# A change to a kernel

A Trainium2 kernel in raw Bass. Each change is traced through the code before it is run; then its result is given, and at the end why.

## The inputs

From the reference program:

~~~python
D_MODEL = 1024
BATCH = 1
SEQ = 512
DEPTH = 2
DEC_BATCH = 8
DEC_SEQ = 8
PAST_LEN = 1024
PAGE_SIZE = 128
HEAD_DIM = 64
N_HEADS_FOX = D_MODEL // (2 * HEAD_DIM)
N_HEADS_DIFF = D_MODEL // (4 * HEAD_DIM)
DIFF_VDIM = 2 * HEAD_DIM
FOX_WIDTH = N_HEADS_FOX * HEAD_DIM
DIFF_QK_WIDTH = N_HEADS_DIFF * 2 * HEAD_DIM
DIFF_V_WIDTH = N_HEADS_DIFF * DIFF_VDIM
L0_KV_WIDTH = FOX_WIDTH + DIFF_QK_WIDTH
N_HEADS_DSA = D_MODEL // HEAD_DIM
N_KV_DSA = N_HEADS_DSA // 4
IDX_HEADS = 4
IDX_DIM = 64
TOPK_MAX = 256
D_FF = ((8 * D_MODEL + 3 * 256 - 1) // (3 * 256)) * 256
ROPE_THETA = 10000.0
Q_BLOCK = 128
LAMBDA_INIT = 0.8 - 0.6 * math.exp(-0.3 * 0)
FORGET_BIAS_CENTER = 2.0
EPS = 1e-6
L0_WIDTHS = (FOX_WIDTH, FOX_WIDTH, FOX_WIDTH, N_HEADS_FOX, DIFF_QK_WIDTH, DIFF_QK_WIDTH, DIFF_V_WIDTH)
L1_WIDTHS = (N_HEADS_DSA * HEAD_DIM, N_KV_DSA * HEAD_DIM, N_KV_DSA * HEAD_DIM, IDX_HEADS * IDX_DIM, IDX_DIM, IDX_HEADS)
kernel_name = 'hybrid_fox_diff_dsa_step'
~~~

The reference program's inputs, by name, type and shape:

~~~text
x_prompt: float32 [1, 512, 1024]
x_sample: float32 [8, 8, 1024]
cache_l0_k: float32 [80, 128, 1024]
cache_l0_v: float32 [80, 128, 1024]
cache_l0_logf: float32 [80, 128, 8]
cache_l1_k: float32 [80, 128, 4, 64]
cache_l1_v: float32 [80, 128, 4, 64]
cache_l1_kidx: float32 [80, 128, 64]
page_table: int32 [8, 8]
attn_norm0: float32 [1024]
w_in0: float32 [1024, 3080]
b_f0: float32 [8]
qn_fox0: float32 [64]
kn_fox0: float32 [64]
qn_diff0: float32 [64]
kn_diff0: float32 [64]
lam_q1_0: float32 [64]
lam_k1_0: float32 [64]
lam_q2_0: float32 [64]
lam_k2_0: float32 [64]
subln0: float32 [128]
w_out0: float32 [1024, 1024]
ffn_norm0: float32 [1024]
w_gate0: float32 [1024, 2816]
w_up0: float32 [1024, 2816]
w_down0: float32 [2816, 1024]
attn_norm1: float32 [1024]
w_in1: float32 [1024, 1860]
qn_dsa1: float32 [64]
kn_dsa1: float32 [64]
w_out1: float32 [1024, 1024]
ffn_norm1: float32 [1024]
w_gate1: float32 [1024, 2816]
w_up1: float32 [1024, 2816]
w_down1: float32 [2816, 1024]
~~~

## The kernel

This version passes the check below. Parts that the changes do not touch are left out, as marked.

~~~python
from contextlib import ExitStack
import math
import numpy as np
import concourse.bass as bass
from concourse import mybir
P = 128
D_MODEL, SEQ, DEC_BATCH, DEC_SEQ = 1024, 512, 8, 8
PAST_LEN, PAGE_SIZE, HEAD_DIM = 1024, 128, 64
N_PAGES = PAST_LEN // PAGE_SIZE
SAMP = DEC_BATCH * DEC_SEQ
TOK = SEQ + SAMP
WIDE = TOK + SAMP
PT = SEQ // P
NT = PT + 1
KC = D_MODEL // P
# ... lines 16 to 18 left out
FOX = D_MODEL // (2 * HEAD_DIM)
DIFF = D_MODEL // (4 * HEAD_DIM)
# ... lines 21 to 23 left out
KEYS = PAST_LEN + DEC_SEQ
BANK = 512
# ... lines 26 to 38 left out
ds = bass.ds
def rows_of(t):
    return P if t < PT else SAMP
def bc(ap, axis, n):
    shape = list(ap.shape)
    shape.insert(axis, n)
    return ap.unsqueeze(axis).to_broadcast(shape)
def constant_table():
    cols, at = [], {}
    def put(name, a):
        a = np.asarray(a, np.float32)
        full = np.zeros((P, a.shape[1]), np.float32)
        full[:a.shape[0]] = a
        at[name] = (sum(c.shape[1] for c in cols), a.shape[1])
        cols.append(full)
    i = np.arange(P)
    put("ident", np.eye(P))
    put("causal", np.where(i[None, :] <= i[:, None], 0.0, NEG))
# ... lines 57 to 64 stand in the diff
    put("page_tri", (s[:, None] // N_PAGES == s[None, :] // N_PAGES) & (s[:, None] < s[None, :]))
    put("tok_tri", (s[:, None] // DEC_SEQ == s[None, :] // DEC_SEQ) & (s[:, None] <= s[None, :]))
    put("same_batch", s[:, None] // DEC_SEQ == s[None, :] // DEC_SEQ)
    second = (row_head >= FOX) & (row_head % 2 == 1)
    put("is_first", ~second[:, None])
    put("is_second", -second[:, None].astype(float))
# ... lines 71 to 80 left out
    return np.ascontiguousarray(np.concatenate(cols, axis=1)), at
CONST, CONST_AT = constant_table()
class Steps:
    def __init__(self, eng, sem, before=0):
        self.eng, self.sem, self.before, self.n = eng, sem, before, 0
    def ok(self, ins):
        self.n += 1
        return ins.then_inc(self.sem, 1)
    def wait(self):
        self.eng.wait_ge(self.sem, self.before + self.n)
class Kernel:
    pass
class Weights:
    SIZE = 4 * BANK
    def __init__(self, K, sem):
        self.K, self.tiles, self.issued, self.counts, self.landed = K, [], 0, [0, 0], []
# ... lines 97 to 104 left out
    def add(self, parts):
# ... lines 106 to 119 left out
    def hi(self, act, n, landed_more=0):
# ... lines 121 to 123 left out
    def lo(self, dve, n, count_more=0):
        if n < len(self.tiles):
            dve.wait_ge(self.split_hi, n + 1 + count_more)
            dve.tensor_tensor(self.K.w_lo[:, n % 2, :], self.K.w_raw[:, n % 2, :],
                              self.K.w_hi[:, n % 2, :].bitcast(F32), ALU.subtract).then_inc(self.split_lo, 1)
# ... lines 129 to 145 left out
def column_tile(w, k0, kn, c0, cn):
    def parts(slot):
# ... lines 148 to 150 left out
def paired_tile(w, g, c0, cn):
    def parts(slot):
# ... lines 153 to 157 left out
def gate_up_tile(wg, wu, c0):
    def parts(slot):
# ... lines 160 to 162 left out
class NormToFeatures:
    def __init__(self, nc, K, mem, gain, tag, rows_ready, banks):
        self.nc, self.K, self.gain, self.rows_ready, self.banks = nc, K, gain, rows_ready, banks
        names = ("squared", "mean_ok", "rstd_ok", "scaled", "turned", "out_act", "out_dve", "gain_in")
        self.S = {x: K.sem(f"{tag}_{x}") for x in names}
        sb = lambda name, shape: mem.enter_context(nc.sbuf_tensor(f"{tag}_{name}", shape, F32))
# ... lines 169 to 190 left out
    def root_of(self, pool, t):
        n = rows_of(t)
        pool.wait_ge(self.S["mean_ok"], t + 1)
        pool.tensor_tensor(self.rstd[0:n, t:t + 1], self.ms[0:n, t:t + 1], self.K.c("minus_half")[0:n, 0:1],
                           ALU.pow).then_inc(self.S["rstd_ok"], 1)
    def scale(self, dve, t):
        n = rows_of(t)
        self.rows_ready(dve, t)
        dve.wait_ge(self.S["rstd_ok"], t + 1)
        if t >= 2:
            dve.wait_ge(self.S["turned"], 2 * (t - 1))
# ... lines 202 to 206 left out
    def turn(self, pe, t):
        n = rows_of(t)
        pe.wait_ge(self.S["scaled"], t + 1)
        for half in range(2):
# ... lines 211 to 217 left out
            ins.then_inc(self.S["turned"], 1)
    def pieces(self, t):
        n = rows_of(t)
        for half in range(2):
            u = 2 * t + half
            src = self.bank(u).rearrange("p (c n) -> p c n", n=P)[:, :, 0:n]
            hi, lo = (x[:, 4 * half:4 * half + 4, t * P:t * P + n] for x in (self.K.feat_hi, self.K.feat_lo))
            yield u, src, hi, lo, self.K.feat_hi[:, 4 * half:4 * half + 4, TOK:WIDE]
    def out_hi(self, act, t):
        for u, src, hi, _, _ in self.pieces(t):
            act.wait_ge(self.S["turned"], u + 1)
            act.activation(hi, src, ACT.Copy).then_inc(self.S["out_act"], 1)
    def out_lo(self, dve, t):
        for u, src, hi, lo, below in self.pieces(t):
            dve.wait_ge(self.S["out_act"], u + 1)
            dve.wait_ge(self.S["turned"], u + 1)
            if t == PT:
                dve.tensor_tensor(below, src, hi.bitcast(F32), ALU.subtract)
            dve.tensor_tensor(lo, src, hi.bitcast(F32), ALU.subtract).then_inc(self.S["out_dve"], 1)
def load_and_norm(nc, K, gain, tag):
    rows_in = [K.sem(f"rows_landed_{t}") for t in range(NT)]
    const, small = K.sem("const_landed"), K.sem("small_landed")
    W = K.weights
# ... lines 241 to 251 left out
    with ExitStack() as mem:
        norm = NormToFeatures(nc, K, mem, gain, tag, lambda eng, t: eng.wait_ge(rows_in[t], 16), (0, 1, 2, 3))
# ... lines 254 to 318 left out
def project(nc, K, parts, tag, aside=None, side=None):
    names = ("multiplied", "squared", "mean_ok", "rstd_ok", "gained", "psum_free", "roped", "scaled", "turned",
             "tables", "turned_out", "copied", "chain", "copies_stored", "passed", "lower_out", "whole")
    S = {n: K.sem(f"{tag}_{n}") for n in names}
# ... lines 323 to 329 left out
        it = Item(p, t)
# ... lines 331 to 350 left out
    for it in info:
        it.store_before = None
# ... lines 353 to 356 left out
    W = K.weights
# ... lines 358 to 363 left out
        W.used[p.tiles[-1][0]] = (S["multiplied"], NT * (i + 1))
# ... lines 365 to 371 left out
    for i, it in enumerate(info):
# ... lines 373 to 376 left out
    with ExitStack() as mem:
        sb = lambda name, shape: mem.enter_context(nc.sbuf_tensor(f"{tag}_{name}", shape, F32))
# ... lines 379 to 417 left out
        def _(pe):
# ... lines 419 to 427 left out
            for b, p in enumerate(parts):
                block_items = info[b * NT:(b + 1) * NT]
                for a, (tile, chunks) in enumerate(p.tiles):
                    W.ready(pe, tile)
                    hi, lo = (x[:, 0:len(chunks) * p.width].rearrange("p (k n) -> p k n", n=p.width)
                              for x in W.parts_of(tile))
                    last = a == len(p.tiles) - 1
                    for t, it in enumerate(block_items):
# ... lines 436 to 443 left out
                        if last:
                            ins.then_inc(S["multiplied"], 1)
# ... lines 446 to 454 left out
        def _(act):
            def turn_out(it):
                act.wait_ge(S["turned"], it.head + 1)
# ... lines 458 to 468 left out
            def store_copies(it):
                act.wait_ge(S["copied"], it.copy + 1)
# ... lines 471 to 478 left out
            for b in range(len(parts)):
                now = info[b * NT:(b + 1) * NT]
                for x in range(NT + 3):
                    if x < NT:
                        it = now[x]
                        splits(act, W.hi, b * NT + x)
                        if it.norm is not None:
                            act.wait_ge(S["multiplied"], b * NT + x + 1)
# ... lines 487 to 507 left out
        def _(pool):
            def power(it):
                n, m, nh = it.rows, it.norm, it.p.heads // HEAD_DIM
                pool.wait_ge(S["mean_ok"], m + 1)
                pool.tensor_tensor(rstd[0:n, m % 2, 0:nh], ms[0:n, m % 2, 0:nh], K.c("minus_half")[0:n, 0:nh],
                                   ALU.pow).then_inc(S["rstd_ok"], 1)
# ... lines 514 to 542 left out
        def _(dve):
            s = Steps(dve, S["chain"])
            def mean(i):
# ... lines 546 to 548 left out
                if m >= 2:
                    dve.wait_ge(S["rstd_ok"], m - 1)
# ... lines 551 to 553 left out
                s.wait()
                dve.tensor_scalar(ms[0:n, m % 2, 0:nh], ms[0:n, m % 2, 0:nh], 1.0 / HEAD_DIM, EPS,
                                  ALU.mult, ALU.add).then_inc(S["mean_ok"], 1)
            def join(i):
                it = info[i]
                ps = K.ps[:, i % MAIN, 0:it.p.width]
                dve.wait_ge(S["multiplied"], i + 1)
# ... lines 561 to 563 left out
                dve.tensor_copy(lower, ps[SAMP:2 * SAMP, :]).then_inc(S["lower_out"], 1)
                dve.wait_ge(S["lower_out"], i // NT + 1)
                dve.tensor_tensor(ps[0:SAMP, :], ps[0:SAMP, :], lower, ALU.add).then_inc(S["whole"], 1)
                dve.wait_ge(S["whole"], i // NT + 1)
            def leave_psum(i):
# ... lines 569 to 571 left out
                dve.wait_ge(S["multiplied"], i + 1)
                if it.t == PT:
                    dve.wait_ge(S["whole"], i // NT + 1)
                if p.copies:
# ... lines 576 to 579 left out
                    ins.then_inc(S["copied"], 1)
                if m is not None:
                    dve.wait_ge(S["rstd_ok"], m + 1)
# ... lines 583 to 590 left out
                    s.wait()
# ... lines 592 to 603 left out
                else:
                    dve.wait_ge(S["copied"], it.copy + 1)
                    dve.sem_inc(S["psum_free"], 1)
            def rotate(i, src):
# ... lines 608 to 614 left out
                s.wait()
# ... lines 616 to 622 left out
                s.wait()
                res_free(dve, it)
                if p.heads == 5 * HEAD_DIM:
# ... lines 626 to 629 left out
                    s.wait()
# ... lines 631 to 665 left out
                    if picks is not None:
                        picks.vector(dve, b, x)
class ForgetGates:
# ... lines 669 to 675 stand in the diff
        self.S["pages_in"] = nc.alloc_semaphore(name="gates_pages_in")
        sb = lambda name, shape, dt=F32: mem.enter_context(nc.sbuf_tensor("gates_" + name, shape, dt))
        self.w_hi, self.w_lo = sb("w_hi", [P, KC, FOX], F32R), sb("w_lo", [P, KC, FOX], F32R)
        self.low, self.e = sb("low", [P, NT, FOX]), sb("e", [P, NT, FOX])
# ... lines 680 to 688 stand in the diff
        self.BY_GATE = [bank[0:FOX, 0:self.CUTS[h + 1] - self.CUTS[h]] for h in range(2)]
        self.TOKENS = bank[:, 0:NT * FOX].rearrange("p (t h) -> p t h", h=FOX)
        self.CP, self.CARRY, self.NEW = bank[0:FOX, :], bank[0:SAMP, 0:FOX], bank[0:FOX, P:P + SAMP]
        self.halves = [lambda x: x[:, 0:PT, :], lambda x: x[0:SAMP, PT, :]]
    def place(self, a, b):
        self.by_gate = [x[0:FOX, 0:self.CUTS[h + 1] - self.CUTS[h]] for h, x in enumerate((a, b))]
    def tensor(self, pe, slot):
        K, S = self.K, self.S
        if slot in (0, 2):
            half = slot // 2
            if half == 0:
                pe.wait_ge(S["weights_lo"], 1)
            else:
                pe.wait_ge(S["copied"], 1)
# ... lines 703 to 706 left out
            ins.then_inc(S["multiplied"], 1)
        if slot == 4:
            pe.wait_ge(S["copied"], 2)
# ... lines 710 to 713 left out
            ins.then_inc(S["turned"], 1)
# ... lines 715 to 728 left out
    def begin_scalar(self, act):
        act.activation(self.w_hi[:, :, :], self.K.w_gates[:, :, :], ACT.Copy).then_inc(self.S["weights_hi"], 1)
    def scalar(self, act, b, x):
        K, S = self.K, self.S
        if (b, x) == (0, 0):
            act.wait_ge(S["column"], 1)
        if (b, x) == (0, 1):
            act.wait_ge(S["added"], 2)
# ... lines 737 to 743 left out
        if (b, x) == (0, 3):
            act.wait_ge(S["plus_one"], 2)
# ... lines 746 to 748 left out
        K = self.K
        pool.indirect_dma_start(self.page_logf, None, K.cache_l0_logf.rearrange("n k h -> n (k h)"),
                                bass.IndirectOffsetOnAxis(ap=K.page_rows[:, 0:1], axis=0)).then_inc(self.S["pages_in"], 16)
    def split_weights(self, dve):
        dve.wait_ge(self.S["weights_hi"], 1)
        dve.tensor_tensor(self.w_lo[:, :, :], self.K.w_gates[:, :, :], self.w_hi[:, :, :].bitcast(F32), ALU.subtract)\
           .then_inc(self.S["weights_lo"], 1)
    def begin_vector(self, dve):
        K, S = self.K, self.S
        s = self.chain = Steps(dve, S["chain"])
# ... lines 759 to 765 stand in the diff
            dve.tensor_tensor_reduce(self.prod[:, :], K.lams[:, 2 * i, :], K.lams[:, 2 * i + 1, :], 1.0, 0.0,
                                     ALU.mult, ALU.add, self.lam_sum[:, i:i + 1]).then_inc(S["lam_sum"], 1)
        for half in range(2):
            dve.wait_ge(S["multiplied"], half + 1)
            dve.tensor_copy(self.by_gate[half], self.BY_GATE[half]).then_inc(S["copied"], 1)
    def vector(self, dve, b, x):
        K, S, s = self.K, self.S, self.chain
        if (b, x) == (0, 0):
            dve.wait_ge(S["turned"], 1)
            dve.tensor_tensor(K.logf[:, 0:PT, :], self.TOKENS[:, 0:PT, :], bc(K.bias_f[:, :], 1, PT), ALU.add)\
               .then_inc(S["added"], 1)
            dve.tensor_tensor(K.logf[0:SAMP, PT, :], self.TOKENS[0:SAMP, PT, :], K.bias_f[0:SAMP, :], ALU.add)\
               .then_inc(S["added"], 1)
            dve.wait_ge(S["added"], 2)
            for p in self.halves:
                dve.tensor_scalar(p(self.low), p(K.logf), 0.0, None, ALU.min).then_inc(S["low_ok"], 1)
        if (b, x) == (0, 2):
            dve.wait_ge(S["act"], 4)
            for p in self.halves:
                dve.tensor_scalar(p(self.e), p(self.e), 1.0, None, ALU.add).then_inc(S["plus_one"], 1)
        if (b, x) == (1, 0):
            dve.wait_ge(S["low_ok"], 2)
            dve.wait_ge(S["act"], 6)
            for p in self.halves:
                dve.tensor_tensor(p(K.logf), p(self.low), p(self.e), ALU.subtract).then_inc(S["logf_ok"], 1)
        if (b, x) == (1, 4):
            dve.wait_ge(S["summed"], 1)
            s.wait()
            s.ok(dve.tensor_scalar(K.c_rows[0:FOX, :], self.CP, -1.0, None, ALU.mult))
            s.wait()
# ... lines 796 to 798 left out
        if (b, x) == (2, 0):
            dve.wait_ge(S["pages_in"], 16)
            by_head = self.page_logf.rearrange("p (k h) -> p h k", h=FOX)
            for h in range(FOX):
                s.ok(dve.tensor_tensor_scan(self.page_cum[:, h, :], by_head[:, h, :], self.zero[0:SAMP, :], 0.0,
                                            ALU.add, ALU.add))
            s.wait()
            dve.tensor_copy(self.total[:, :], self.page_cum[:, :, PAGE_SIZE - 1]).then_inc(S["scanned"], 1)
        if (b, x) == (3, 0):
            dve.wait_ge(S["summed"], 2)
# ... lines 809 to 818 stand in the diff
                                   ALU.subtract, ALU.add))
            s.wait()
            s.ok(dve.tensor_scalar(K.coef[:, :], K.c("is_second"), K.lam[:, 0:1], K.c("is_first"),
                                   ALU.mult, ALU.add))
            s.ok(dve.tensor_scalar(K.minus_lam[:, :], K.lam[:, :], -1.0, None, ALU.mult))
            s.ok(dve.tensor_scalar(K.subln_col8[:, :], K.subln_col[:, :], 1.0 - LAMBDA_INIT, None, ALU.mult))
            s.wait()
    def sync(self, sp, i):
        K, S, scr = self.K, self.S, self.K.fox_rows
        if i == 4:
            sp.wait_ge(S["logf_ok"], 2)
# ... lines 830 to 845 stand in the diff
    S = {n: K.sem(f"{tag}_{n}") for n in names}
    turned, out = (S["turned_0"], S["turned_1"]), (S["out_0"], S["out_1"])
    PAIRS = HEADS // 2
    units = [(p, qt) for p in range(PAIRS) for qt in range(PT)]
# ... lines 850 to 852 left out
    with ExitStack() as mem:
        sb = lambda name, shape: mem.enter_context(nc.sbuf_tensor(f"{tag}_{name}", shape, F32))
# ... lines 855 to 858 left out
        O, R = K.ps[:, 6, :], K.ps[:, 7, :]
# ... lines 860 to 864 left out
        def _(pe):
# ... lines 866 to 881 left out
            def turn(u):
                p, qt = units[u]
                for i in range(1 if mixed(p) else 2):
# ... lines 885 to 894 left out
                    ins.then_inc(turned[i], 1)
# ... lines 896 to 926 left out
        def _(act):
            def exps(u):
                act.wait_ge(S["shifted"], u + 1)
                if u >= 3:
                    act.wait_ge(turned[0], u - 2)
                    if n_plain[u - 2]:
                        act.wait_ge(turned[1], n_plain[u - 2])
                for i in range(2):
                    act.activation(keys_of(u, i), K.ps[:, 2 * (u % 2) + i, 0:width(u)], ACT.Exp,
                                   bias=minus[:, 2 * u + i:2 * u + i + 1],
                                   accum_out=total[:, 2 * u + i:2 * u + i + 1]).then_inc(S["exped"], 1)
            def turn_out(u):
                act.wait_ge(turned[0], u + 1)
# ... lines 940 to 942 left out
                if not mixed(units[u][0]):
                    act.wait_ge(turned[1], n_plain[u + 1])
# ... lines 945 to 959 left out
        if retired or any(mixed(p) for p in range(PAIRS)):
            @block.gpsimd
            def _(pool):
                for lo, hi in number_runs(retired):
                    pool.sem_clear(range(lo, hi))
# ... lines 965 to 971 left out
        def _(dve):
# ... lines 973 to 988 left out
            def blend(u):
                if mixed(units[u][0]):
                    dve.wait_ge(S["scaled"], n_mixed[u + 1])
                    s.wait()
                    dve.scalar_tensor_tensor(out=keys_of(u, 0), in0=keys_of(u, 1), scalar=scale[:, 2 * u + 1:2 * u + 2],
                                             in1=keys_of(u, 0), op0=ALU.mult, op1=ALU.add).then_inc(S["blended"], 1)
# ... lines 995 to 1018 left out
class EarlyKeys:
    def __init__(self, K, tag, cache_k, first_at):
        self.K, self.cache_k = K, cache_k
        self.k_in = [K.sem(f"{tag}_k_in_{j}") for j in range(N_PAGES)]
# ... lines 1023 to 1032 left out
class HeadNorm:
    def __init__(self, K, name, views, squares, sums, banks):
        self.K, self.views, self.squares, self.banks = K, views, squares, banks
        names = ("squared", "summed", "mean_ok", "rstd_ok", "spread", "normed")
        self.S = {x: K.sem(f"{name}_{x}") for x in names}
# ... lines 1038 to 1055 left out
    def mean(self, dve):
        dve.wait_ge(self.S["summed"], 1)
        dve.tensor_scalar(self.norm[:, 0, :], self.sums, 1.0 / P, EPS, ALU.mult, ALU.add).then_inc(self.S["mean_ok"], 1)
    def root(self, pool):
        pool.wait_ge(self.S["mean_ok"], 1)
        pool.tensor_tensor(self.norm[:, 1, :], self.norm[:, 0, :], self.K.c("minus_half")[:, 0:self.n * self.per],
                           ALU.pow).then_inc(self.S["rstd_ok"], 1)
    def bank(self, k):
        return self.banks[k % len(self.banks)]
    def spread(self, pe):
        pe.wait_ge(self.S["rstd_ok"], 1)
# ... lines 1067 to 1081 left out
                                     op0=ALU.mult, op1=ALU.mult).then_inc(self.S["normed"], 1)
    def done(self, eng):
        eng.wait_ge(self.S["normed"], self.n)
def sample_attention(nc, K, tag, cache_k, cache_v, new_v, row_bias, bias_sel, width, chunks, fill_q, new_k, new_mask,
# ... lines 1086 to 1093 stand in the diff
    units = [((j,), range(4 * a, 4 * a + 4)) for j in range(N_PAGES) for a in range(chunks // 4)] if chunks >= 4 else \
            [(range(j, j + per_bank), range(chunks)) for j in range(0, N_PAGES, per_bank)]
    half_units = len(units) // 2
    rows4 = [slice(32 * i, 32 * i + 32) for i in range(4)]
    group_chunks = [(2 * i, 2 * i + 1) if chunks == KC else (i // 2,) for i in range(4)]
    vw = width // 4
    with ExitStack() as mem:
        sb = lambda name, shape: mem.enter_context(nc.sbuf_tensor(f"{tag}_{name}", shape, F32))
        kslot = sb("kslot", [P, N_PAGES, width])
        vslot = sb("vslot", [P, N_PAGES, width])
# ... lines 1104 to 1110 stand in the diff
        pt = sb("pt", [P, N_PAGES, P])
        ptn = sb("ptn", [DEC_SEQ, P])
        st = sb("st", [P, 10])
        o_sb = sb("o_sb", [P, max(vw, P)])
        subln, kt_first = None, kt
        if early is not None and early.kt_elsewhere:
            kt_first = [vslot.rearrange("p j d -> p (j d)")[:, g * BANK * chunks:(g + 1) * BANK * chunks]
# ... lines 1118 to 1120 left out
            subln = HeadNorm(K, "p_subln", [K.att[:, 4 + h, 0:SEQ] for h in range(DIFF)], squares,
                             K.ps[:, 7, :], [K.ps[:, x, :] for x in (5, 6, 7)])
        def is_first(b):
            return early is not None and isinstance(b, int) and b == 0
        block = mem.enter_context(nc.Block())
        SC, NEWS, NEWT, O = K.ps[:, 2:4, :], K.ps[:, 4, 0:DEC_SEQ], K.ps[0:DEC_SEQ, 4, P:2 * P], K.ps[:, 7, 0:vw]
# ... lines 1127 to 1133 left out
        def _(sp):
            def page_ids(b):
                return [sp.value_load(K.pages[0:1, n:n + 1], min_val=0, max_val=cache_k.shape[0] - 1)
                        for n in range(b * N_PAGES, (b + 1) * N_PAGES)]
            def load_k(b, ids, pages_of):
                for j in pages_of:
                    i = [n for n, (pages, _) in enumerate(units) if j in pages][-1]
                    sp.wait_ge(S["turned_dve"] if i % 2 else S["turned_act"], b * half_units + i // 2 + 1)
                    sp.dma_start(kslot[:, j, :], cache_k[ds(ids[j], 1), :, :].rearrange("a k d -> (a k) d"))\
# ... lines 1143 to 1149 stand in the diff
                    sp.dma_start(vnew[:, :], new_v(b)).then_inc(S["new_v_in"], 16)
                    if is_first(b) and early.kt_elsewhere:
                        sp.wait_ge(S["scored"], 4)
                for j in pages_of:
                    sp.dma_start(vslot[:, j, :], cache_v[ds(ids[j], 1), :, :].rearrange("a k d -> (a k) d"))\
# ... lines 1155 to 1169 left out
        def _(pe):
# ... lines 1171 to 1180 left out
            def score_groups(dst, bias_row, keys_at):
                pe.matmul(dst, bias_sel, bias_row, start=True, stop=True)
                for x in range(len(group_chunks[0])):
                    for i in range(4):
                        c = group_chunks[i][x]
                        ins = pe.matmul(dst[rows4[i], :], qz[:, c, rows4[i]], keys_at(c), start=False,
                                        stop=True, skip_group_check=True)
# ... lines 1188 to 1201 stand in the diff
                    for j in range(4):
                        ins = pe.transpose(K.ps[:, 5 + g, j * P:(j + 1) * P],
                                           probs[:, (4 * g + j) * P:(4 * g + j + 1) * P], K.c("ident"))
                    if g == 1:
                        ins = pe.transpose(NEWT, probs[:, PAST_LEN:KEYS], K.c("ident"))
                    ins.then_inc(S["pt_turned"], 1)
            def weigh(b):
                pe.wait_ge(S["new_v_in"], b * 16 + 16)
# ... lines 1210 to 1289 left out
                    keys(b + 1, stretch[x])
            exps(LAST)
            probs_out(LAST)
        @block.gpsimd
# ... lines 1294 to 1299 stand in the diff
            s0.ok(dve.memset(qz[:, :, :], 0.0))
            dve.memset(o_sb[:, :], 0.0)
            s0.wait()
            dve.sem_inc(S["kt_dve"], 1)
# ... lines 1304 to 1312 left out
            def shift(b, s):
# ... lines 1314 to 1321 left out
                s.wait()
                s.ok(dve.tensor_reduce(st[:, 2:3], snew[:, :], AX, ALU.max))
                s.wait()
                dve.tensor_reduce(st[:, 3:4], st[:, 0:3], AX, ALU.max, negate=True).then_inc(S["shifted"], 1)
            def weights(b, s):
                dve.wait_ge(S["exped"], b * 3 + 3)
                s.ok(dve.tensor_reduce(st[:, 7:8], st[:, 4:7], AX, ALU.add))
                s.wait()
                s.ok(dve.reciprocal(st[:, 8:9], st[:, 7:8]))
                s.wait()
                if coef is not None:
                    s.ok(dve.tensor_scalar(st[:, 9:10], st[:, 8:9], coef, None, ALU.mult))
                    s.wait()
            def probs_out(b, s):
# ... lines 1336 to 1340 left out
                s.wait()
# ... lines 1342 to 1374 left out
def add_product(nc, K, tag, lhs_at, tiles, split=False, gain=None, store=None, subln=False):
    W = K.weights
    multiplied, added, passed, upper = (K.sem(f"{tag}_{x}") for x in ("multiplied", "added", "passed", "upper_added"))
# ... lines 1378 to 1386 left out
    def rows_ready(eng, t):
        eng.wait_ge(added, NT + t + 1)
    with ExitStack() as mem:
# ... lines 1390 to 1406 left out
        def _(pe):
            for half in range(2):
                first, last = tiles[half][0][1][0], tiles[half][-1][1][-1]
                for tile, chunks in tiles[half]:
                    W.ready(pe, tile)
                    hi, lo = (x[:, 0:len(chunks) * BANK].rearrange("p (k n) -> p k n", n=BANK)
                              for x in W.parts_of(tile))
                    for t in range(NT):
                        item = half * NT + t
                        if item >= 8 and chunks[0] == first:
                            pe.wait_ge(added, item - 7)
                        for i, c in enumerate(chunks):
                            if split and item == 0:
                                pe.wait_ge(lo_ok, c + 1)
                            elif split and item == PT:
                                pe.wait_ge(lo_ok, KC + 1)
# ... lines 1423 to 1429 left out
                        if chunks[-1] == last:
                            ins.then_inc(multiplied, 1)
# ... lines 1432 to 1468 left out
        def _(dve):
            if split:
                for c in range(KC):
                    dve.wait_ge(hi_ok, c + 1)
                    dve.tensor_tensor(K.feat_lo[:, c, 0:SEQ], K.att[:, c, 0:SEQ], K.feat_hi[:, c, 0:SEQ].bitcast(F32),
                                      ALU.subtract).then_inc(lo_ok, 1)
# ... lines 1475 to 1479 left out
                dve.wait_ge(hi_ok, KC + 1)
                dve.tensor_tensor(K.feat_hi[:, :, TOK:WIDE], K.att[:, :, SEQ:TOK], K.feat_hi[:, :, SEQ:TOK].bitcast(F32),
                                  ALU.subtract).then_inc(lo_ok, 1)
            if late is not None:
                W.lo(dve, late)
            def add(item):
                half, t = divmod(item, NT)
                dst = K.resid[0:rows_of(t), t, half * BANK:(half + 1) * BANK]
                dve.wait_ge(multiplied, item + 1)
                if t == PT:
                    dve.tensor_tensor(dst, dst, K.ps[0:SAMP, item % 8, :], ALU.add).then_inc(upper, 1)
                    dve.wait_ge(upper, half + 1)
                    dve.tensor_tensor(dst, dst, K.ps[SAMP:2 * SAMP, item % 8, :], ALU.add).then_inc(added, 1)
                else:
                    dve.tensor_tensor(dst, dst, K.ps[:, item % 8, :], ALU.add).then_inc(added, 1)
            for tile, _ in tiles[0][:-1]:
                W.split_after(dve, tile, W.lo)
            for t in range(NT):
                if t == NT - 1:
                    dve.wait_ge(multiplied, NT)
# ... lines 1500 to 1513 left out
            dve.wait_ge(added, 2 * NT)
def gate_up(nc, K, tag, act_hi, act_lo, first, n_chunks):
    S = {n: K.sem(f"{tag}_{n}") for n in ("multiplied", "silu_ok", "up_ok", "hi_ok", "chunk_ok")}
    W = K.weights
# ... lines 1518 to 1524 left out
    with ExitStack() as mem:
# ... lines 1526 to 1543 left out
        def _(pe):
            def step(n, x, i):
                tile = first + x
                W.ready(pe, first, n)
                hi, lo = (v.rearrange("p (a k n) -> p a k n", a=2, k=KC) for v in W.parts_of(tile))
# ... lines 1549 to 1556 left out
                ins.then_inc(S["multiplied"], 1)
            every_chunk(pe, step)
        @block.scalar
        def _(act):
            def step(n, x, i):
                act.wait_ge(S["multiplied"], n + 1)
# ... lines 1563 to 1575 left out
        def _(dve):
            dve.sem_inc(S["up_ok"], 2)
            def step(n, x, i):
# ... lines 1579 to 1591 left out
                dve.tensor_tensor(at(act_lo, n, SEQ, 0, SEQ), flat(x)[:, 0:SEQ],
                                  at(act_hi, n, WIDE, 0, SEQ).bitcast(F32), ALU.subtract).then_inc(S["chunk_ok"], 1)
# ... lines 1594 to 1599 left out
class SampleTop:
    HALVES = 2 * (K_SAMPLE // 8)
    def __init__(self, nc, K, mem):
        self.K = K
# ... lines 1604 to 1607 left out
    def half(self, dve, s, i):
        s.wait()
# ... lines 1610 to 1613 left out
        if i == self.HALVES - 1:
            s.wait()
# ... lines 1616 to 1622 left out
        self.K = K
# ... lines 1624 to 1626 left out
        K = self.K
# ... lines 1628 to 1632 left out
class PromptTop:
# ... lines 1634 to 1636 left out
        self.K = K
# ... lines 1638 to 1644 left out
    def rounds(self, dve, count):
        s = self.s
        for _ in range(count):
            s.wait()
            for i, v in enumerate(self.views):
                s.ok(dve.max(self.best[:, i, :], v))
            s.wait()
# ... lines 1652 to 1654 left out
    def vector(self, dve, b, x):
        if b < 2 and x == NT:
            self.rounds(dve, 3)
        if b == 2 and x == NT:
            self.rounds(dve, 1)
            self.s.wait()
    def begin_vector(self, dve):
        self.begin(dve)
# ... lines 1663 to 1669 stand in the diff
    def masks_ready(self, pe):
        pe.wait_ge(self.mask_ok, PT)
def score_keys(nc, K, top, sample_top, kidx_pages):
    names = ("kidx_turned", "kt_ok", "p_scored", "p_relu", "p_ok", "s_scored", "s_relu", "s_mixed", "chain",
             "weights_in", "weights_out", "q_ok", "mix_ok")
    S = {n: K.sem("scores_" + n) for n in names}
    GROUP = 4
    with ExitStack() as mem:
        sb = lambda name, shape: mem.enter_context(nc.sbuf_tensor("scores_" + name, shape, F32))
        relu = sb("relu", [P, 4, SEQ])
        kt = sb("kt", [P, DEC_BATCH, 4, P])
# ... lines 1681 to 1687 left out
        NEWS, NEWO = K.ps[:, 0, 0:DEC_SEQ], K.ps[0:32, 3, 0:DEC_SEQ]
        @block.sync
        def _(sp):
            sp.dma_start(K.idx_weights, K.wi[0:SAMP, PT, :]).then_inc(S["weights_out"], 16)
            sp.wait_ge(S["weights_out"], 16)
            by = K.idx_weights.rearrange("(g b q) h -> b h q g", g=2, b=GROUP)
            with nc.allow_non_contiguous_dma(reason="256 words"):
                for b in range(GROUP):
                    for h in range(IDXH):
                        at = 32 * b + DEC_SEQ * h
                        sp.dma_start(wt[at:at + DEC_SEQ, :], by[b, h]).then_inc(S["weights_in"], 16)
        @block.tensor
        def _(pe):
            for u, (qt, h) in enumerate(p_units):
                if u >= 4:
                    pe.wait_ge(S["p_relu"], u - 3)
                lo = (h % 2) * HEAD_DIM
# ... lines 1705 to 1714 left out
            def scores(g):
# ... lines 1716 to 1720 left out
                for j in range(N_PAGES):
                    lo = (j % 2) * HEAD_DIM
# ... lines 1723 to 1741 left out
            pe.wait_ge(kidx_pages.landed, 16 * N_PAGES * DEC_BATCH)
# ... lines 1743 to 1750 left out
        def _(act):
            def relus(g):
# ... lines 1753 to 1757 left out
                act.activation(srelu[:, PAST_LEN:KEYS], NEWS, ACT.Relu).then_inc(S["s_relu"], 1)
# ... lines 1759 to 1772 left out
        def _(dve):
# ... lines 1774 to 1780 left out
            s.wait()
# ... lines 1782 to 1810 left out
            s.wait()
            top.s.wait()
class Results:
    def __init__(self, K):
        self.K, self.done = K, K.sem("results_stored")
    def store(self, sp, t):
        K = self.K
        dst = K.y_prompt[0, t * P:(t + 1) * P, :] if t < PT else K.y_sample.rearrange("b t d -> (b t) d")
# ... lines 1819 to 1821 left out
def two_layers(nc, K):
    W = K.weights = Weights(K, lambda name: nc.alloc_semaphore(name=name))
# ... lines 1824 to 1851 left out
    def ffn(tag, halves, next_gain=None, store=None):
        with ExitStack() as mem:
            act_hi, act_lo = (mem.enter_context(nc.sbuf_tensor(f"{tag}_act_{x}", [P, FH * n], F32R))
                              for x, n in (("hi", WIDE), ("lo", SEQ)))
            def lhs(c, t):
                hi = act_hi[:, c * WIDE + t * P:c * WIDE + (t + 1) * P]
# ... lines 1858 to 1863 left out
    with ExitStack() as layer:
        sb = lambda mem, name, shape: mem.enter_context(nc.sbuf_tensor(name, shape, F32))
        qs, ks = sb(layer, "qs0", [P, KC, SAMP]), sb(layer, "ks0", [P, KC, SAMP])
        K.logf = sb(layer, "logf", [P, NT, FOX])
        with ExitStack() as pr:
# ... lines 1869 to 1884 left out
            parts = [q_part("qa", 0, False, 0), k_part("ka", 1, False, 0), v_part("va", 0),
                     q_part("qb", 2, True, 4), k_part("kb", 3, True, 4), v_part("vb", 512)]
            K.c_rows, K.c_sel = (pr.enter_context(nc.sbuf_tensor(name, shape, F32R))
# ... lines 1888 to 1903 left out
        def fill_q0(dve, qz, b, ok):
# ... lines 1905 to 1910 left out
            ins.then_inc(ok, 1)
        def out0_fn(dve, OT, b):
            now = ds(b * DEC_SEQ + SEQ, DEC_SEQ)
            for x in range(2):
                o = OT[:, x, :].rearrange("p (i x a q) -> p i x a q", i=4, x=2, a=2)[:, :, x]
                for half in range(2):
                    rows = slice(half * HEAD_DIM, (half + 1) * HEAD_DIM)
                    dve.tensor_copy(K.att[rows, x:4:2, now], o[rows, 0:2, half, :])
                ins = dve.tensor_reduce(K.att[:, 4 + x:8:2, now], o[:, 2:4].rearrange("p i a q -> p i q a"), AX, ALU.add)
# ... lines 1920 to 1926 stand in the diff
    renew_semaphores(nc, K)
    with ExitStack() as layer:
        sb = lambda mem, name, shape: mem.enter_context(nc.sbuf_tensor(name, shape, F32))
        qs, ks = sb(layer, "qs1", [P, KC, SAMP]), sb(layer, "ks1", [P, 2, SAMP])
        vs = sb(layer, "vs1", [SAMP, 256])
        with ExitStack() as pr:
# ... lines 1933 to 1939 left out
            parts = [Part(l1["idx"], 324, 320, None, True,
# ... lines 1941 to 1967 left out
        def fill_q1(dve, qz, b, ok):
# ... lines 1969 to 1974 left out
            ins.then_inc(ok, 1)
# ... lines 1976 to 1997 left out
def renew_semaphores(nc, K):
    runs = number_runs(K.phase_sems)
    with nc.Block() as block:
        @block.gpsimd
        def _(pool):
            for lo, hi in runs:
                pool.sem_clear(range(lo, hi))
    for h in K.phase_sems:
        nc.release_semaphore(h)
    K.phase_sems = []
def build(nc, ins, outs, const_in):
    with ExitStack() as ctx:
        sb = lambda name, shape, dt=F32: ctx.enter_context(nc.sbuf_tensor(name, shape, dt))
        K = Kernel()
        K.x_prompt, K.x_sample, K.cache_l0_k = ins["x_prompt"], ins["x_sample"], ins["cache_l0_k"]
        K.cache_l0_v, K.cache_l0_logf, K.cache_l1_k = ins["cache_l0_v"], ins["cache_l0_logf"], ins["cache_l1_k"]
        K.cache_l1_v, K.cache_l1_kidx, K.page_table = ins["cache_l1_v"], ins["cache_l1_kidx"], ins["page_table"]
        K.b_f0, K.subln0, K.w_in0 = ins["b_f0"], ins["subln0"], ins["w_in0"]
        K.w_out0, K.w_gate0, K.w_up0 = ins["w_out0"], ins["w_gate0"], ins["w_up0"]
        K.w_down0, K.w_in1, K.w_out1 = ins["w_down0"], ins["w_in1"], ins["w_out1"]
        K.w_gate1, K.w_up1, K.w_down1 = ins["w_gate1"], ins["w_up1"], ins["w_down1"]
        flat = lambda x: x.rearrange("b t d -> (b t) d")
        heads_flat = lambda x: x.rearrange("b t g d -> (b t) (g d)")
        K.y_prompt, K.y_sample = outs["y_prompt"], outs["y_sample"]
        K.p_l0_k, K.p_l0_v, K.p_l0_logf = flat(outs["p_l0_k"]), flat(outs["p_l0_v"]), flat(outs["p_l0_logf"])
        K.p_l1_kidx, K.s_l0_k, K.s_l0_v = flat(outs["p_l1_kidx"]), flat(outs["s_l0_k"]), flat(outs["s_l0_v"])
        K.s_l0_logf, K.s_l1_kidx = flat(outs["s_l0_logf"]), flat(outs["s_l1_kidx"])
        K.p_l1_k, K.p_l1_v, K.s_l1_k = heads_flat(outs["p_l1_k"]), heads_flat(outs["p_l1_v"]), heads_flat(outs["s_l1_k"])
        K.s_l1_v = heads_flat(outs["s_l1_v"])
        K.phase_sems = []
# ... lines 2028 to 2031 left out
        K.sem = sem
        K.const_in = const_in
        K.head_gains = [ins[n] for n in ("qn_fox0", "kn_fox0", "qn_diff0", "kn_diff0", "qn_dsa1", "kn_dsa1")]
# ... lines 2035 to 2041 stand in the diff
        K.resid = sb("resid", [P, NT, D_MODEL])
        feat_hi_at = nc.sbuf_base
        K.feat_hi = sb("feat_hi", [P, KC, WIDE], F32R)
        feat_lo_at = nc.sbuf_base
        K.feat_lo = sb("feat_lo", [P, KC, TOK], F32R)
        K.att = nc.alloc_sbuf_tensor_at("att", [P, KC, TOK], F32, offset=feat_lo_at)
        K.mask = nc.alloc_sbuf_tensor_at("mask", [P, PT, SEQ], BF16, offset=feat_hi_at)
        K.sample_mask = nc.alloc_sbuf_tensor_at("sample_mask", [SAMP, KEYS], BF16, offset=feat_hi_at + 4 * SEQ * 2)
        K.query_bf = nc.alloc_sbuf_tensor_at("query_bf", [DEC_SEQ, P], BF16, offset=feat_hi_at + 16 * SEQ * 2)
        K.kt0 = nc.alloc_sbuf_tensor_at("kt0", [P, 2 * Weights.SIZE], F32, offset=feat_hi_at)
# ... lines 2052 to 2057 stand in the diff
        K.subln_col, K.subln_col8 = sb("subln_col", [P, 1]), sb("subln_col8", [P, 1])
        K.bias_f = sb("bias_f", [P, FOX])
        K.q_gain, K.q_column = sb("q_gain", [P, 1]), sb("q_column", [P, 1])
        K.w_gates = sb("w_gates", [P, KC, FOX])
        K.pages = sb("pages", [1, DEC_BATCH * N_PAGES], I32)
        K.page_rows = sb("page_rows", [DEC_BATCH * N_PAGES, 1], I32)
        K.lams = sb("lams", [P, 4, HEAD_DIM])
        K.lam, K.minus_lam, K.coef = sb("lam", [P, 1]), sb("minus_lam", [P, 1]), sb("coef", [P, 1])
# ... lines 2066 to 2093 left out
~~~

## The check

Each version is built for the chip and then run in the instruction-level simulator with its race detector on. The run must end, and the outputs must be finite and agree with the reference within bounds. A version can fail by a data race, a semaphore race, a deadlock, NaN or inf, wrong values, a read of memory that it has not written, or a refusal by the build. The simulator fills memory that was never written with NaN and refuses most reads of bytes that still belong to an earlier tile. The race detector takes semaphore waits and drains, with what follows from them, as order. Queue order serves between TensorE's matmuls and transposes, except in the row-tile case below; on another engine it does not order a compute instruction's write after an earlier compute instruction's read, whatever the distance. It also counts as data races, when nothing orders them, two engines on one PSUM bank and 32-partition quadrant, reads included; two matmuls from different row tiles of one tiling mode into one bank and quadrant; and two Pool instructions in which different Q7 cores both read or both write the same 16 partitions, the cores being counted from each operand's start partition. A wait on an engine's compute instruction covers its earlier compute instructions. Most reads of SBUF or PSUM bytes last written under another tensor's name are refused, padding included.

## Change 1, to the kernel above

~~~diff
--- before.py
+++ after.py
@@ -57,8 +57,10 @@
     put("step", np.arange(SEQ)[None, :] >= i[:, None])
     row_head, row_query = i // DEC_SEQ, i % DEC_SEQ
     h8 = np.arange(8)
-    put("fox_sel", -(h8[:, None] == row_head[None, :]).astype(float))
-    put("query_sel", h8[:, None] == row_query[None, :])
+    selections = np.zeros((P, P))
+    selections[0:2 * FOX] = -((i[:2 * FOX, None] % FOX) == row_head[None, :]).astype(float)
+    selections[32:32 + DEC_SEQ] = h8[:, None] == row_query[None, :]
+    put("selections", selections)
     put("new_mask", np.where(h8[None, :] <= row_query[:, None], 0.0, NEG))
     put("idx_sel", (i[:, None] // 32 == i[None, :32] // DEC_SEQ) & (i[:, None] % DEC_SEQ == i[None, :32] % DEC_SEQ))
     s = np.arange(SAMP)
@@ -669,7 +671,7 @@
     CUTS = (0, 2 * P, TOK)
     def __init__(self, nc, K, mem, rows):
         self.nc, self.K, self.rows = nc, K, rows
-        names = ("weights_hi", "weights_lo", "multiplied", "copied", "turned", "added", "low_ok", "act", "plus_one",
+        names = ("parts", "weights_hi", "weights_lo", "multiplied", "copied", "turned", "added", "low_ok", "act", "plus_one",
                  "logf_ok", "column", "stored", "summed", "rows_out", "scanned", "sums_out", "scratch", "lam_sum", "lam_exp",
                  "chain")
         self.S = {n: K.sem("gates_" + n) for n in names}
@@ -680,9 +682,10 @@
         pages = sb("pages", [P, PAGE_SIZE * FOX])
         self.page_logf = pages[0:SAMP, :]
         self.page_cum = pages[SAMP:2 * SAMP, :].rearrange("p (h k) -> p h k", h=FOX)
+        self.cum = [K.c_sel[SAMP:2 * SAMP, :, :], self.page_cum.bitcast(F32R)]
+        self.new = [sb("new_" + x, [FOX, SAMP], F32R) for x in ("hi", "lo")]
         self.zero = sb("zero", [P, PAGE_SIZE])
         self.total, self.carry = sb("total", [SAMP, FOX]), sb("carry", [P, FOX])
-        self.new_row = sb("new_row", [FOX, SAMP])
         self.prod = sb("prod", [P, HEAD_DIM])
         self.lam_sum, self.lam_exp = sb("lam_sum", [P, 2]), sb("lam_exp", [P, 2])
         bank = K.ps[:, 5, :]
@@ -759,7 +762,7 @@
         dve.tensor_scalar(K.q_column[:, :], K.q_gain[:, :], SCALE, None, ALU.mult).then_inc(S["column"], 1)
         s.ok(dve.memset(self.zero[:, :], 0.0))
         s.ok(dve.memset(K.c_rows[:, :].bitcast(F32), 0.0))
-        s.ok(dve.tensor_copy(K.c_sel[:, :, :], bc(K.c("gate_sel"), 2, P)))
+        s.ok(dve.tensor_copy(K.fox_sel[32:32 + 2 * FOX, :], K.c("selections")[0:2 * FOX, :]))
         for i in range(2):
             if i:
                 dve.wait_ge(S["lam_sum"], 1)
@@ -809,10 +812,19 @@
             s.ok(dve.tensor_copy(self.carry[SAMP:2 * SAMP, :], self.CARRY))
             s.wait()
             dve.wait_ge(S["scanned"], 1)
-            dve.tensor_tensor(self.page_cum, self.page_cum, bc(self.carry[SAMP:2 * SAMP, :], 2, PAGE_SIZE), ALU.add)\
-               .then_inc(S["sums_out"], 1)
+            s.ok(dve.tensor_tensor(self.page_cum, self.page_cum, bc(self.carry[SAMP:2 * SAMP, :], 2, PAGE_SIZE), ALU.add))
             dve.wait_ge(S["summed"], 3)
-            dve.tensor_copy(self.new_row[:, :], self.NEW).then_inc(S["sums_out"], 1)
+            s.ok(dve.tensor_copy(self.new[0][:, :], self.NEW))
+            s.wait()
+            dve.tensor_tensor(self.new[1][:, :], self.NEW, self.new[0][:, :].bitcast(F32), ALU.subtract)\
+               .then_inc(S["parts"], 1)
+            dve.tensor_copy(self.cum[0], self.page_cum).then_inc(S["sums_out"], 1)
+            dve.wait_ge(S["sums_out"], 1)
+            dve.tensor_tensor(self.cum[1], self.page_cum, self.cum[0].bitcast(F32), ALU.subtract).then_inc(S["sums_out"], 1)
+        if (b, x) == (5, 3):
+            dve.wait_ge(S["scratch"], 16 * (2 + 2 * DEC_BATCH))
+            s.ok(dve.tensor_copy(K.c_sel[:, :, :], bc(K.c("gate_sel"), 2, P)))
+            s.wait()
         if (b, x) == (3, 1):
             dve.wait_ge(S["lam_exp"], 1)
             s.ok(dve.tensor_scalar(K.lam[:, :], self.lam_exp[:, 0:1], self.lam_exp[:, 1:2], LAMBDA_INIT,
@@ -830,16 +842,18 @@
             for t in range(NT):
                 sp.dma_start(self.rows(t), K.logf[0:rows_of(t), t, :]).then_inc(S["stored"], 16)
         if i == 8:
-            sp.wait_ge(S["sums_out"], 1)
-            for b in range(DEC_BATCH):
-                dst = scr[b, :, 0:PAST_LEN].rearrange("h (j k) -> j h k", j=N_PAGES)
-                sp.dma_start(dst, self.page_cum[b * N_PAGES:(b + 1) * N_PAGES, :, :]).then_inc(S["scratch"], 16)
-            sp.wait_ge(S["sums_out"], 2)
-            sp.dma_start(scr[:, :, PAST_LEN:KEYS].rearrange("b h t -> h b t"),
-                         self.new_row[:, :].rearrange("h (b t) -> h b t", b=DEC_BATCH)).then_inc(S["scratch"], 16)
+            sp.wait_ge(S["parts"], 1)
+            for x in range(2):
+                sp.dma_start(scr[:, x, :, PAST_LEN:KEYS].rearrange("b h t -> h b t"),
+                             self.new[x][:, :].bitcast(F32).rearrange("h (b t) -> h b t", b=DEC_BATCH)).then_inc(S["scratch"], 16)
+            for x in range(2):
+                sp.wait_ge(S["sums_out"], x + 1)
+                for b in range(DEC_BATCH):
+                    dst = scr[b, x, :, 0:PAST_LEN].rearrange("h (j k) -> j h k", j=N_PAGES)
+                    sp.dma_start(dst, self.cum[x][b * N_PAGES:(b + 1) * N_PAGES, :, :].bitcast(F32)).then_inc(S["scratch"], 16)
     def end_sync(self, sp):
         sp.wait_ge(self.S["stored"], 16 * NT)
-        sp.wait_ge(self.S["scratch"], 16 * (1 + DEC_BATCH))
+        sp.wait_ge(self.S["scratch"], 16 * (2 + 2 * DEC_BATCH))
 def prompt_attention(nc, K, tag, q_at, k_at, v_at, gates, mask, mixed, sample_top=None, early_keys=None, retired=(), prompt_top=None):
     names = ("scored", "shifted", "exped", "summed", "scaled", "blended", "turned_0", "turned_1", "out_0", "out_1",
              "weighed", "read_out", "finished", "chain")
@@ -1086,8 +1100,9 @@
                      coef, out, early=None):
     names = ("q_ok", "turned_act", "turned_dve", "kt_act", "kt_dve", "scored", "shifted",
              "exped", "o_read", "pt_turned", "pt_act", "pt_dve", "weighed", "o_copied", "o_turned", "chain",
-             "new_v_in", "bias_in")
+             "new_v_in", "bias_in", "bias_ok")
     S = {n: K.sem(f"{tag}_{n}") for n in names}
+    rounded = bias_sel.dtype == F32R
     k_in = [K.sem(f"{tag}_k_in_{j}") for j in range(N_PAGES)] if early is None else early.k_in
     v_in = [K.sem(f"{tag}_v_in_{j}") for j in range(N_PAGES)]
     per_bank = BANK // P // chunks if chunks <= 4 else 0
@@ -1104,7 +1119,10 @@
         kt = [half.rearrange("p (c n) -> p c n", n=BANK)[:, 0:chunks, :] for half in (K.kt0[:, :], K.w_raw.rearrange("p a n -> p (a n)"))]
         qz = sb("qz", [P, chunks, P])
         vnew = sb("vnew", [DEC_SEQ, width])
-        bias = mem.enter_context(nc.sbuf_tensor(f"{tag}_bias", [DEC_SEQ, KEYS], bias_sel.dtype))
+        bias = mem.enter_context(nc.sbuf_tensor(f"{tag}_bias", [32 + 2 * FOX if rounded else DEC_SEQ, KEYS],
+                                                F32 if rounded else bias_sel.dtype))
+        bias_rows = bias[32:32 + 2 * FOX, :].bitcast(F32R) if rounded else bias[:, :]
+        bias_in = bias[0:2 * FOX, :] if rounded else bias[:, :]
         knew = sb("knew", [P, chunks, DEC_SEQ])
         snew = sb("snew", [P, DEC_SEQ])
         probs = sb("probs", [P, KEYS])
@@ -1143,7 +1161,7 @@
                       .then_inc(k_in[j], 16)
             def load_bias(b):
                 sp.wait_ge(S["scored"], b * 3 + 1)
-                sp.dma_start(bias[:, :], row_bias(b)).then_inc(S["bias_in"], 16)
+                sp.dma_start(bias_in, row_bias(b)).then_inc(S["bias_in"], 16)
             def load_v(b, ids, pages_of):
                 if pages_of[0] == 0:
                     sp.wait_ge(S["weighed"], b + 1)
@@ -1188,14 +1206,17 @@
                 ins.then_inc(S["scored"], 1)
             def scores(b):
                 pe.wait_ge(S["q_ok"], b + 1)
-                pe.wait_ge(S["bias_in"], b * 16 + 16)
+                if rounded:
+                    pe.wait_ge(S["bias_ok"], b + 1)
+                else:
+                    pe.wait_ge(S["bias_in"], b * 16 + 16)
                 for g in range(2):
                     pe.wait_ge(S["kt_act"], (b * 2 + g + 1) * (half_units // 2) + 1)
                     pe.wait_ge(S["kt_dve"], (b * 2 + g + 1) * (half_units // 2) + 1)
                     if g == 1:
                         pe.wait_ge(S["o_read"], b + 1)
-                    score_groups(SC[:, g, :], bias[:, g * BANK:(g + 1) * BANK], lambda c: (kt_first if is_first(b) else kt)[g][:, c, :])
-                score_groups(NEWS, bias[:, PAST_LEN:KEYS], lambda c: knew[:, c, :])
+                    score_groups(SC[:, g, :], bias_rows[:, g * BANK:(g + 1) * BANK], lambda c: (kt_first if is_first(b) else kt)[g][:, c, :])
+                score_groups(NEWS, bias_rows[:, PAST_LEN:KEYS], lambda c: knew[:, c, :])
             def turn_probs(b):
                 for g in range(2):
                     pe.wait_ge(S["exped"], b * 3 + (1, 3)[g])
@@ -1294,6 +1315,10 @@
         def _(pool):
             if subln is not None:
                 subln.root(pool)
+            if rounded:
+                for b in range(DEC_BATCH):
+                    pool.wait_ge(S["bias_in"], b * 16 + 16)
+                    pool.tensor_copy(bias_rows, bias_in).then_inc(S["bias_ok"], 1)
         @block.vector
         def _(dve):
             s0 = Steps(dve, S["chain"])
@@ -1663,7 +1688,7 @@
         self.rounds(dve, self.ROUNDS - self.WITH_SCORES - 7)
     def masks(self, dve):
         K = self.K
-        dve.tensor_copy(K.query_bf[:, :], K.c("query_sel")[0:DEC_SEQ, :])
+        dve.tensor_copy(K.query_bf[:, :], K.c("selections")[32:32 + DEC_SEQ, :])
         dve.tensor_copy(K.mask[:, 0, 0:P], K.c("causal")).then_inc(self.mask_ok, 1)
         for i, v in enumerate(self.views):
             to_mask(dve, K.mask[:, i + 1, 0:(i + 2) * P], v).then_inc(self.mask_ok, 1)
@@ -1920,7 +1945,7 @@
             return ins
         sample_attention(
             nc, K, "s0", K.cache_l0_k, K.cache_l0_v, lambda b: K.s_l0_v[ds(b * DEC_SEQ, DEC_SEQ), :],
-            lambda b: K.fox_rows[ds(b, 1), :, :].rearrange("a h k -> (a h) k"), K.c("fox_sel")[0:FOX, :], D_MODEL, KC, fill_q0,
+            lambda b: K.fox_rows[ds(b, 1), :, :, :].rearrange("a s h k -> (a s h) k"), K.fox_sel[32:32 + 2 * FOX, :], D_MODEL, KC, fill_q0,
             ks, K.c("new_mask"), K.coef[:, 0:1], out0_fn, early)
     add_product(nc, K, "o0", lambda c, t: feat_lhs(K, c, t), out0, split=True, gain=1, subln=True)
     ffn("f0", ffn0, next_gain=2)
@@ -2035,7 +2060,7 @@
         K.norm_gains = [ins[n] for n in ("attn_norm0", "ffn_norm0", "attn_norm1", "ffn_norm1")]
         K.lam_vecs = [ins[n] for n in ("lam_q1_0", "lam_k1_0", "lam_q2_0", "lam_k2_0")]
         scratch = lambda name, shape: nc.dram_tensor(name, shape, F32, kind="Internal").ap()
-        K.fox_rows = scratch("fox_rows", (DEC_BATCH, FOX, KEYS))
+        K.fox_rows = scratch("fox_rows", (DEC_BATCH, 2, FOX, KEYS))
         K.mask_rows = nc.dram_tensor("mask_rows", (DEC_BATCH, DEC_SEQ, KEYS), BF16, kind="Internal").ap()
         K.idx_weights = scratch("idx_weights", (SAMP, IDXH))
         K.ps = ctx.enter_context(nc.psum_tensor("ps", [P, 8, BANK], F32))
@@ -2052,6 +2077,7 @@
         K.w_raw = sb("w_raw", [P, 2, Weights.SIZE])
         K.w_hi, K.w_lo = sb("w_hi", [P, 2, Weights.SIZE], F32R), sb("w_lo", [P, 2, Weights.SIZE], F32R)
         K.const = sb("const", [P, const_in.shape[1]])
+        K.fox_sel = sb("fox_sel", [32 + 2 * FOX, P], F32R)
         K.ident_bf, K.causal_bf = sb("ident_bf", [P, P], BF16), sb("causal_bf", [P, P], BF16)
         K.c = lambda name: K.const[:, CONST_AT[name][0]:CONST_AT[name][0] + CONST_AT[name][1]]
         K.head_gain = sb("head_gain", [P, 6, HEAD_DIM])
~~~

### Trace

1. Hunks in order.
- `constant_table`: `fox_sel` and `query_sel` merge into `selections` (rows 0-15 and 32-39).
- `ForgetGates.__init__`: new semaphore `parts`; `cum` = [`c_sel[64:128]`, `page_cum` as F32R]; `new_hi`, `new_lo` [8, 64] F32R replace `new_row`.
- `begin_vector`: the `c_sel` fill gives way to a copy into `K.fox_sel[32:48]`.
- `vector` (3,0): hi/lo splits; `parts`, `sums_out`. New slot (5,3): `c_sel` fill behind `scratch`.
- `sync`, `end_sync`: 18 DMAs into `fox_rows`, wait for 288.
- `sample_attention`: `bias_ok`, `rounded`; `bias` [48, 1032] F32, `bias_in` = rows 0-15, `bias_rows` = rows 32-47 as F32R; TensorE waits `bias_ok`; a Pool copy per batch.
- `masks`: `query_bf` from `selections[32:40]`.
- s0 call and `build`: `fox_rows` (8, 2, 8, 1032); `K.fox_sel` [48, 128] F32R.

2. Constants. `selections[r, c]` is -1 where `r % 8 == c // 8`: rows 0-7 and 8-15 both equal the old `fox_sel`, so the 16-row product gives -(hi + lo) for columns 0-63 and 0 above. Rows 32-39 hold the old `query_sel`. `(a s h)` puts hi in rows 0-7 and lo in 8-15, matching. Both matmul operands start at partition 32, both F32R, 16 rows. `fox_sel[32:48]` is written by the first instructions of `begin_vector`, in an earlier block than s0.

3. DVE slot (3,0). The `s.wait()` after the `new[0]` copy covers the `page_cum` add and that copy, so `new[1]` and the `cum[0]` copy read finished data. `wait_ge(sums_out, 1)` orders the subtraction after the `cum[0]` write and after that copy's read of `page_cum`. Both SBUF inputs of the subtraction start at partition 64; `new[1]` has one PSUM input. The shape of `c_sel` is left out; `bc(gate_sel, 2, P)` gives it a last dimension of 128, fitting [64, 8, 128].

4. SP at `i == 8`. `parts >= 1` covers both `new` writes, since a wait covers earlier DVE instructions. x = 0 waits `sums_out >= 1`, x = 1 waits 2. Count: 2 + 8 + 8 = 18 DMAs, 288 = `16 * (2 + 2*8)`, the full total, so no partial set of increments meets it. The (5,3) fill overwrites `c_sel[64:128]` only after 288, hence after the eight DMAs reading `cum[0]`. There are six parts (b = 0..5) and ScalarE's x runs to 7; the DVE loop bounds and the first TensorE reader of `c_sel` are left out.

5. `bias` protocol, counts. `scored` rises three times per batch; `load_bias(b)` waits `3b + 1`, which implies a preset of 1 (line left out). b = 0: waits 1, DMA, `bias_in` 16, Pool copy, `bias_ok` 1, TensorE scores, `scored` 4. b = 1: waits 4. Does DMA 1 overwrite `bias_in` while Pool copy 0 reads it? `scored` 4 follows matmuls behind `bias_ok >= 1`, so no. Does Pool copy 1 overwrite `bias_rows` under TensorE reads of batch 0? It waits `bias_in >= 32`, whose DMA waited `scored >= 4`, so no. b = 7: waits 22, then 128, then 8. Only one bias DMA is in flight at a time.

6. Pool against Pool. The check counts two Pool instructions in which different Q7 cores both read or both write the same 16 partitions. Every copy reads partitions 0-15 with core 0 and, counted from the operand's start, writes 32-47 with core 0; the copies are also chained through step 5. `subln.root` works on another tensor with all 128 partitions; `norm` partitions 32-47 are written by core 2 and the copy writes partitions 32-47 with core 0, but different bytes. Is that pair ordered? No wait on `rstd_ok` is printed before the copy loop. `root` also reads partitions 0-15 with core 0, the same core as the copy's read. The write pair is the open point: root writes partitions 32-47 by core 2, the first copy writes partitions 32-47 by core 0, counted from start partition 32. The rule as stated speaks of "the same 16 partitions", not of the same bytes.

7. Is there an indirect order between `root` and copy 0? Copy 0 waits only `bias_in >= 16`. That DMA waits `scored >= 1`, the preset, which is not derived from `rstd_ok` in any printed line. `root` waits `mean_ok`; its completion raises `rstd_ok`, waited on by `spread(pe)`. Nothing printed puts `rstd_ok` before the first bias DMA. Queue order does not help: the Trainium skill, "GPSIMD Engine Reference", states that consecutive Pool instructions are no barrier between the cores, each starting the next instruction when its own share ends. So root and copy 0 are unordered, with different cores writing partitions 32-47. `subln` is set in the branch of s0 (`p_subln` over `K.att[:, 4 + h]`, DIFF heads), the same call in which `rounded` is true. This matches the check's third extra race class on every schedule, provided root's output covers partitions 32-47: `self.norm[:, 1, :]` and `minus_half[:, ...]` take all 128 partitions.

8. Deadlock? Pool runs `root` before the copies, so `scores(0)` now depends, through `bias_ok`, on `mean_ok`, hence on DVE's `mean` and TensorE's `summed`. If TensorE issues the subln sums after `scores(0)`, the cycle closes. The TensorE and DVE main sequences are left out, so this stays open; the subln squares use spare buffers of the first batch, and `sums` sit in bank 7, which `O` later takes.

9. Legality. F32R outputs from DVE copies appear in the split code already, and the DMAs read `cum` and `new` through `bitcast(F32)`, so no cast is asked of SP's queue; the Trainium skill, "DMA: Bandwidth & Descriptors", reserves casts for GpSimd. The bias DMA writes an F32 destination from F32. Whether Pool may write F32R, or shift partitions 0-15 to 32-47 in a copy, the Trainium skill does not say; this is a possible refusal. `cum[1]` is an F32R view of a tensor whose other writers write F32, but it feeds no matmul. `bias` mixes a DMA-written F32 part and an F32R part on separate partitions.

10. Space. `fox_sel` adds 512 B, `new_*` 512 B against 256 B removed, one constant block of 128 columns saves 512 B; `bias` stays 4128 B per partition. Growth is about 256 B. Three semaphores are added.

11. s1. `bias_sel` is BF16, `rounded` is false, and the path equals the old one, with `query_bf` from rows 32-39 by a single-input DVE copy.

12. Weighing. Values, counts and the cross-engine orders of steps 3 to 5 close. A refusal over the Pool copy would come first but rests on nothing stated; the deadlock of step 8 rests on unseen lines. The printed fault is step 7: `subln.root(pool)` and the first `pool.tensor_copy(bias_rows, bias_in)` write partitions 32-47 from different Q7 cores with no wait between them. The uncertainty is whether the detector needs overlapping bytes. The forecast is a data race.

Verdict before the run: it fails with a data race (chance of passing: 40 in 100).

### Result

The version failed with a data race.

~~~text
RaceCondition: Serialization hazard (Pool instruction with Q7 core 2 writing SBUF partitions 32-47 then Pool instruction with Q7 core 0 writing SBUF partitions 32-47): the earlier instruction is Pool instruction #58 and engine Pool is only synchronized with Pool instructions through #57 when the current instruction issues; two Q7 cores both reading, or both writing, the same 16 SBUF partitions at the same time can corrupt data and hang the Pool engine (seen on trn2 hardware). Make the Pool engine wait for the earlier instruction's completion before it issues the current one.
Earlier instruction:
I-5041 :  PL TensorTensor wait:S[p_subln_mean_ok]>=1 out=[dt.float32@lams_set+64:[[256, 128], [1, 16]]] in=[dt.float32@lams_set:[[256, 128], [1, 16]], dt.float32@const_set+1130:[[1795, 128], [1, 16]]] op=AluOpType.pow  update:S[p_subln_rstd_ok]++1
Current instruction:
I-5043 :  PL TensorCopy wait:S[s0_bias_in]>=16 out=[dt.float32r@s0_bias_set+33024:[[1032, 16], [1, 1032]]] in=[dt.float32@s0_bias_set:[[1032, 16], [1, 1032]]]  update:S[s0_bias_ok]++1
~~~

## Trying a fix

Step 7 found this fault. I-5041, Pool instruction #58, is `subln.root(pool)` writing `norm`, core 2 on partitions 32-47. I-5043 is the first `bias_rows` copy, core 0. Pool is synchronized only through #57; the copy must wait for `rstd_ok`.

~~~diff
--- before.py
+++ after.py
@@ -1316,4 +1316,5 @@
             if subln is not None:
                 subln.root(pool)
+                pool.wait_ge(subln.S["rstd_ok"], 1)
             if rounded:
                 for b in range(DEC_BATCH):
~~~

`root` raises `rstd_ok` once on completion, so the new wait is met by Pool's own instruction and orders it before every copy. The failing run issued I-5043 after I-5041, whose `mean_ok` wait was therefore met before `scores(0)`, so the deadlock of step 8 is unlikely. Later copies are chained through `scored`. A second fault may have been hidden: a row-tile conflict from the bias matmul at partition 32, or a value fault. A pass is likelier. Chance of passing: 80 in 100.

The patched version passed the check.

The run confirms that ordering `root` before the copies removes the reported race and that no second fault was hidden under the check; it does not show the result on a chip, where the patched version was not run. The patch cures the fault: Pool now waits for `root` to complete. It gives up only the overlap of `root` with the first copy, keeps the whole change, and no other printed place needs mending.

## Why change 1 failed

The deciding rule comes from the message and the check's terms: two Pool instructions in which different Q7 cores both write the same 16 partitions race when unordered, even in different tensors and at different bytes. The Trainium skill, "GPSIMD Engine Reference", confirms that consecutive Pool instructions are no barrier. Before the change, no copy with an offset start followed `root` in this block. The message says that such overlap can corrupt data and hang Pool, as seen on trn2, so a chip is at risk.

The trace in hindsight. Steps 6 and 7 decided it. Step 9's "F32R outputs from DVE copies appear in the split code already" is false: the printed splits use `act.activation(..., ACT.Copy)` and `tensor_tensor`; the DVE copy into F32R was the `c_sel` fill. Step 12's doubt is settled: overlapping bytes are not needed. The patched version keeps the F32R Pool copy and runs `root` before the copies, so step 9's refusal and step 8's deadlock do not occur under the check. Steps 3, 4, 5 (preset of `scored`), 7, 8 and 11 (the s1 call) rested on left-out lines.

To carry over. When a change adds or moves a Pool compute instruction, moves an operand's start partition, or takes a wait away, map the cores of each operand from that operand's start and compare them with the other Pool instructions that may still be running, even on other tensors. Where different cores both read or both write the same 16 partitions, look for a wait or an explicit drain before the later one that implies the earlier one's completion, for instance a wait directly on its semaphore or through a chain of waits.
